# A change to a kernel

A Trainium2 kernel in raw Bass. Each change is traced through the code before it is run; then its result is given, and at the end why.

## The inputs

From the reference program:

~~~python
D_MODEL = 1024
BATCH = 1
SEQ = 1024
DEPTH = 2
DEC_BATCH = 8
DEC_SEQ = 8
PAST_LEN = 2048
PAGE_SIZE = 128
HEAD_DIM = 64
N_HEADS_A = 8
N_KV_A = 2
N_HEADS_B = 8
N_KV_B = 8
N_ATTN_HEADS = N_HEADS_A + N_HEADS_B
WINDOW_A = 128
DILATED_BRANCHES = ((128, 1), (512, 4), (2048, 16))
WINDOW_B = 2048
BLK = 128
POOL_WINDOWS = (2, 4, 8, 16)
N_POOL_GROUPS = 4
POOL_GROUP = D_MODEL // N_POOL_GROUPS
POOL_CTX = 15
D_FF = 4 * D_MODEL
N_ATTN_LAYERS = (DEPTH + 1) // 2
N_POOL_LAYERS = DEPTH // 2
RMS_EPS = 1e-6
NEG = -1e30
Q_A = N_HEADS_A * HEAD_DIM
Q_B = N_HEADS_B * HEAD_DIM
KV_A_W = N_KV_A * HEAD_DIM
KV_B_W = N_KV_B * HEAD_DIM
D_IN = Q_A + Q_B + 2 * KV_A_W + 2 * KV_B_W
D_MIX = Q_A + Q_B
kernel_name = "hybrid_swa_sink_dilated_pool_decoder_step"
_drawn_inputs = setup_inputs
def setup_inputs(seed: int = 0) -> dict:
    key = jax.random.key(seed)
    ks = jax.random.split(key, 16)
    nrm = jax.random.normal
    f32 = jnp.float32
    buf_a = min(WINDOW_A, PAST_LEN)
    buf_b = min(WINDOW_B, PAST_LEN)
    return {
        'x_prompt': nrm(ks[0], (BATCH, SEQ, D_MODEL), f32),
        'x_sample': nrm(ks[1], (DEC_BATCH, DEC_SEQ, D_MODEL), f32),
        'cache_a_k': nrm(ks[2], (N_ATTN_LAYERS, DEC_BATCH, buf_a, N_KV_A, HEAD_DIM), f32),
        'cache_a_v': nrm(ks[3], (N_ATTN_LAYERS, DEC_BATCH, buf_a, N_KV_A, HEAD_DIM), f32),
        'cache_b_k': nrm(ks[4], (N_ATTN_LAYERS, DEC_BATCH, buf_b, N_KV_B, HEAD_DIM), f32),
        'cache_b_v': nrm(ks[5], (N_ATTN_LAYERS, DEC_BATCH, buf_b, N_KV_B, HEAD_DIM), f32),
        'state_pool': nrm(ks[6], (N_POOL_LAYERS, DEC_BATCH, POOL_CTX, D_MODEL), f32),
        'norm_g': 1.0 + 0.05 * nrm(ks[7], (DEPTH, 4, D_MODEL), f32),
        'attn_w_in': nrm(ks[8], (N_ATTN_LAYERS, D_MODEL, D_IN), f32) * D_MODEL ** -0.5,
        'attn_w_out': nrm(ks[9], (N_ATTN_LAYERS, D_MIX, D_MODEL), f32) * D_MIX ** -0.5,
        'attn_sinks': 0.5 * nrm(ks[10], (N_ATTN_LAYERS, N_HEADS_A), f32),
        'pool_w': nrm(ks[11], (N_POOL_LAYERS, N_POOL_GROUPS, POOL_GROUP, POOL_GROUP), f32) * POOL_GROUP ** -0.5,
        'pool_scale': 1.0 + 0.1 * nrm(ks[12], (N_POOL_LAYERS, D_MODEL), f32),
        'mlp_w1': nrm(ks[13], (DEPTH, D_MODEL, D_FF), f32) * D_MODEL ** -0.5,
        'mlp_w2': nrm(ks[14], (DEPTH, D_FF, D_MODEL), f32) * D_FF ** -0.5,
    }
def setup_inputs(seed=0):
    import zlib
    import numpy as np
    out = dict(_drawn_inputs(seed))
    spreads = {}
    factors = {}
    for name, (base, spread) in spreads.items():
        noise = np.random.default_rng([zlib.crc32(name.encode()), seed]).standard_normal(out[name].shape)
        drawn = base * np.exp(spread * noise) if base else spread * noise
        out[name] = __import__('jax').numpy.asarray(drawn.astype(out[name].dtype))
    for name, factor in factors.items():
        out[name] = (out[name] * factor).astype(out[name].dtype)
    return out
~~~

## The kernel

This version passes the check below. Parts that the changes do not touch are left out, as marked.

~~~python
from contextlib import ExitStack
import numpy as np
import concourse.bass as bass
from concourse import mybir
F32 = mybir.dt.float32
F32R = mybir.dt.float32r
ALU = mybir.AluOpType
ACT = mybir.ActivationFunctionType
AX = mybir.AxisListType
P = 128
D = 1024
KT = D // P
# ... lines 13 to 15 left out
NS = NB * NQ
TOK = SEQ + NS
PT = SEQ // P
NT = PT + 1
TOKEN_CHUNKS = ((0, 384), (384, 384), (768, 320))
HD = 64
NH = 8
# ... lines 23 to 35 left out
CT = FAR_TILES + NEAR_TILES
def tile_start(t):
    return t * P if t < PT else TOK - P
def new_columns(t):
    return (slice(t * P, (t + 1) * P), slice(0, P)) if t < PT else (slice(SEQ, TOK), slice(P - NS, P))
def slope(n):
    return 2.0 ** (-8.0 * (n + 1) / 16)
def branch_bias(dist, n):
    count = sum(((dist >= 0) & (dist <= w) & (dist % d == 0)).astype(np.float64) for w, d in BRANCHES)
# ... lines 45 to 47 left out
def shape_constants():
    q = np.arange(P)[:, None]
    prompt_a = np.stack([window_bias(P + q - np.arange(2 * P), h) for h in range(NH)], 1)
    prompt_b = np.stack([branch_bias(SEQ - P + q - np.arange(SEQ), NH + h) for h in range(NH)], 1)
    prompt = np.concatenate([np.maximum(x * 8, NEG).reshape(P, -1) for x in (prompt_a, prompt_b)], 1)
    rows = np.empty((CT, P), np.int64)
    p = np.arange(P)
    for t in range(FAR_TILES):
        rows[t] = 16 * (16 * t + p // 8) + p % 8
    for t in range(NEAR_TILES):
        rows[FAR_TILES + t] = FAR + t * P + p
    sample_b = np.zeros((P, CT * P + NQ))
    sample_a = np.zeros((NH * NQ, P + NQ))
    new = np.arange(NQ)
    for h in range(NH):
        for i in range(NQ):
            sample_b[32 * (h // 2) + NQ * (h % 2) + i] = np.concatenate(
                [branch_bias(PAST + i - rows.ravel(), NH + h), branch_bias(i - new, NH + h)])
            sample_a[NQ * h + i] = np.concatenate([window_bias(P + i - p, h), window_bias(i - new, h)])
    pool = np.zeros((P, 4, 3, P), np.float32)
    pool_own = np.zeros((P, 4, NS), np.float32)
    pool_ctx = np.zeros((NB * CTX, 4, NS), np.float32)
# ... lines 70 to 97 left out
class Core:
    def __init__(self, nc, ctx):
        self.nc, self.ctx = nc, ctx
        self.stage_sems = []
        self.ps = ctx.enter_context(nc.psum_tensor("ps", [P, 8, 512], F32))
# ... lines 103 to 106 left out
    def sb(self, name, shape, dt=F32, ctx=None, side=None):
        return (ctx or self.ctx).enter_context(self.nc.sbuf_tensor(name, shape, dt, side=side))
    def sem(self, name):
        self.stage_sems.append(self.nc.alloc_semaphore(name=name))
        return self.stage_sems[-1]
# ... lines 112 to 119 left out
    def banks(self, first, n, width=512):
        return self.ps[:, first:first + n, :].rearrange("p a b -> p (a b)")[:, 0:n * 512 if width == 512 else width]
    def feature_banks(self, first):
        return self.banks(first, 2).rearrange("p (k c) -> p k c", k=KT)
def token_rows(prompt, sample, t):
    if t < PT:
        return [(slice(0, P), prompt[t * P:(t + 1) * P, :])]
    return [(slice(0, P - NS), prompt[SEQ - (P - NS):SEQ, :]), (slice(P - NS, P), sample[0:NS, :])]
# ... lines 128 to 140 left out
def root(core, pool, ms, rstd, shifted, ready, t):
    nc = core.nc
    col = slice(t, t + 1)
# ... lines 144 to 146 left out
class PostNorm:
# ... lines 148 to 160 left out
    def load(self, sp, src, t, pre=None):
# ... lines 162 to 166 left out
        for rows, piece in token_rows(*src, t):
            sp.dma_start(self.x(t)[rows, :], piece).then_inc(self.x_in[t % n], 16)
    def store(self, sp, dst, t):
        sp.wait_ge(self.added, t + 1)
        for rows, piece in stored_rows(*dst, t):
            sp.dma_start(piece, self.x(t)[rows, :]).then_inc(self.stored[t % len(self.slots)], 16)
# ... lines 173 to 216 left out
class Turned:
    def __init__(self, core, tag, xn, ps, xT_hi, xT_lo):
        self.xn, self.ps, self.xT_hi, self.xT_lo = xn, ps, xT_hi, xT_lo
        self.turned = core.sem(tag + "turned")
        self.hi_done = core.sem(tag + "hi_done")
        self.lo_done = core.sem(tag + "lo_done")
# ... lines 223 to 225 left out
    def turn(self, core, pe, pre, t):
        pe.wait_ge(pre.normed, t + 1)
        n = len(self.ps)
        if t >= n:
            pe.wait_ge(self.lo_done, t - n + 1)
        for k in range(KT):
# ... lines 232 to 234 left out
    def take_hi(self, nc, act, t):
        act.wait_ge(self.turned, t + 1)
        c, new = new_columns(t)
        nc.scalar.activation(self.xT_hi[:, :, c], self.ps[t % len(self.ps)][:, :, new], ACT.Copy).then_inc(self.hi_done, 1)
    def take_lo(self, nc, dve, t):
        dve.wait_ge(self.hi_done, t + 1)
        c, new = new_columns(t)
        nc.vector.tensor_tensor(self.xT_lo[:, :, c], self.ps[t % len(self.ps)][:, :, new],
                                self.xT_hi[:, :, c].bitcast(F32), ALU.subtract).then_inc(self.lo_done, 1)
def in_project(core, x_src, gain, w_in, xT_hi, xT_lo, qT, kaT, kbT, v, outs):
# ... lines 245 to 249 left out
    with ExitStack() as mem:
        raw = core.sb("in_raw", [P, 2, KT, W], F32, mem)
        w_hi = core.sb("in_w_hi", [P, 2, KT, W], F32R, mem)
        w_lo = core.sb("in_w_lo", [P, 2, KT, W], F32R, mem)
# ... lines 254 to 256 left out
        x = qT[:, 0:xs, 0:D]
        xn = qT[:, xs:xs + 2, 0:D]
        x_in = [core.sem(f"in_x_in{s}") for s in range(xs)]
        pre = PreNorm(core, "in_pre_", qT[:, xs + 2, 0:D], qT[:, xs + 3, 0:D])
        tn = Turned(core, "in_x_", xn, [core.feature_banks(2 + 2 * i) for i in range(2)], xT_hi, xT_lo)
        raw_in = [core.sem(f"in_raw_in{s}") for s in range(2)]
        hi_done = core.sem("in_hi_done")
        lo_done = core.sem("in_lo_done")
# ... lines 265 to 272 left out
        def k_store(n, t):
            rows = slice(0, P) if t < PT else slice(P - NS, P)
            if n == 0:
                if t < PT - 1:
                    return None
                return (outs["prompt_a_k"] if t < PT else outs["sample_a_k"])[:, :], rows, slice(0, P)
            c = (n - 1) * W
            dst = outs["prompt_b_k"][t * P:(t + 1) * P, c:c + W] if t < PT else outs["sample_b_k"][:, c:c + W]
            return dst, rows, slice(0, W)
        stored_before = {}
        count = [0] * ks
        for i in range(NK * NT):
            stored_before[i] = count[i % ks]
            count[i % ks] += k_store(i // NT, i % NT) is not None
        arrived = [16 * sum(4 if chunks[j] < 2 else 1 for j in range(n % 2, n + 1, 2)) for n in range(len(chunks))]
        with nc.Block() as block:
            @block.sync
            def _(sp):
                def load_x(t):
                    if t >= xs:
                        sp.wait_ge(pre.normed, t - xs + 1)
                    for rows, src in token_rows(*x_src, t):
                        sp.dma_start(x[rows, t % xs, :], src).then_inc(x_in[t % xs], 16)
                load_x(0)
                sp.dma_start(pre.gain, gain.partition_broadcast(P)).then_inc(pre.gain_in, 16)
                for n, c in enumerate(chunks):
# ... lines 299 to 304 left out
                    if n >= 2:
                        sp.wait_ge(lo_done, n - 1)
# ... lines 307 to 309 left out
                    for j in range(2):
                        for half in range(2):
                            src = half * W + (2 * c + j) * HD
                            dst = (2 * j + half) * HD
                            sp.dma_start(raw[:, n % 2, :, dst:dst + HD],
                                         w_rows[:, :, src:src + HD]).then_inc(raw_in[n % 2], 16)
            @block.gpsimd
            def _(pool):
                pre.root(core, pool, 0)
                pre.root(core, pool, 1)
                for i in range(NK * NT):
# ... lines 321 to 323 left out
                    if (piece := k_store(n, t)) is not None:
                        dst, rows, cols = piece
                        pool.wait_ge(kv_taken, i + 1)
                        pool.dma_start(dst, k_rows[rows, i % ks, cols]).then_inc(k_stored[i % ks], 16)
# ... lines 328 to 337 left out
            def _(act):
                def split(n):
# ... lines 340 to 344 left out
                    nc.scalar.activation(w_hi[:, n % 2], raw[:, n % 2], ACT.Copy).then_inc(hi_done, 1)
# ... lines 346 to 352 left out
                for n in range(NKV):
                    for t in range(NT):
# ... lines 355 to 363 left out
                        if n < NK:
# ... lines 365 to 368 left out
                            op = nc.scalar.activation(k_rows[:, i % ks, :], got, ACT.Copy)
                            if n == 0:
                                op = nc.scalar.activation(v[:, t, 0:P], got[:, P:W], ACT.Copy)
                        else:
                            c = P + (n - NK) * W
                            op = nc.scalar.activation(v[:, t, c:c + W], got, ACT.Copy)
# ... lines 375 to 377 left out
                for m in range(KT):
                    act.wait_ge(q_ready, m + 1)
                    for j, (c, w) in enumerate(TOKEN_CHUNKS):
                        op = nc.scalar.activation(qT[:, m, c:c + w], core.ps[:, 3 * (m % 2) + j, 0:w], ACT.Copy)
# ... lines 382 to 386 left out
            def _(dve):
                def lo(n):
                    dve.wait_ge(hi_done, n + 1)
                    nc.vector.tensor_tensor(w_lo[:, n % 2], raw[:, n % 2], w_hi[:, n % 2].bitcast(F32),
                                            ALU.subtract).then_inc(lo_done, 1)
# ... lines 392 to 396 left out
                lo(0)
# ... lines 398 to 409 left out
                for i in range(NT):
# ... lines 411 to 414 left out
                    if i == 4:
                        lo(1)
# ... lines 417 to 419 left out
                for n in range(NK):
# ... lines 421 to 423 left out
                    lo(n + 2)
                for n in range(NK + 2, len(chunks)):
                    lo(n)
            @block.tensor
            def _(pe):
# ... lines 429 to 439 left out
                for n in range(NKV):
                    pe.wait_ge(lo_done, n + 1)
                    for t in range(NT):
                        i = n * NT + t
                        if n == 0:
                            pe.wait_ge(tn.lo_done, t + 1)
# ... lines 446 to 450 left out
                        for k in range(KT):
                            for a, b in ((xT_hi, w_hi), (xT_hi, w_lo), (xT_lo, w_hi)):
                                last = nc.tensor.matmul(core.ps[:, 6 + i % 2, 0:W], a[:, k, c:c + P], b[:, n % 2, k, :],
                                                        start=(k == 0 and b is w_hi and a is xT_hi),
                                                        stop=(k == KT - 1 and a is xT_lo))
                        last.then_inc(kv_ready, 1)
                        if 1 <= i <= NK * NT:
                            turn(i - 1)
                for m in range(KT):
                    n = NKV + m // 2
                    pe.wait_ge(lo_done, n + 1)
                    if m == 0:
                        pe.wait_ge(kT_taken, NK * NT)
                    if m >= 2:
                        pe.wait_ge(q_taken, m - 1)
                    for k in range(KT):
                        for a, b in ((w_hi, xT_hi), (w_hi, xT_lo), (w_lo, xT_hi)):
                            lhs = a[:, n % 2, k, (m % 2) * P:(m % 2 + 1) * P]
                            for j, (c, w) in enumerate(TOKEN_CHUNKS):
                                last = nc.tensor.matmul(core.ps[:, 3 * (m % 2) + j, 0:w], lhs, b[:, k, c:c + w],
                                                        start=(k == 0 and a is w_hi and b is xT_hi),
                                                        stop=(k == KT - 1 and a is w_lo))
                    last.then_inc(q_ready, 1)
def prompt_attention(core, qT, kaT, kbT, v, prompt_bias, sinks):
    nc = core.nc
    SB = 7
    LAG = 5
    WA, WB = 2 * P, SEQ
    HEADS = 2 * NH
    with ExitStack() as mem:
        bias = core.sb("pa_bias", [P, NH * (WA + WB)], F32, mem)
        bias_a = bias[:, 0:NH * WA].rearrange("p (h c) -> p h c", h=NH)
        bias_b = bias[:, NH * WA:].rearrange("p (h c) -> p h c", h=NH)
# ... lines 484 to 491 stand in the diff
        den = core.sb("pa_den", [P, PT, HEADS], F32, mem)
# ... lines 493 to 499 stand in the diff
        biased = core.sem("pa_biased")
        exped = core.sem("pa_exped")
        rden_ready = core.sem("pa_rden_ready")
        normed = core.sem("pa_normed")
        turned = core.sem("pa_turned")
        copied = [core.sem("pa_copied_act"), core.sem("pa_copied_dve")]
# ... lines 506 to 513 stand in the diff
            return j + 4 * half if j < 4 else 2 * (j - 4) + half
        def first_tile(u):
            i, j, _ = parts_of(u)
            return 0 if j >= 4 else max(0, i - 1)
        def n_tiles(u):
            return u // HEADS + 1 - first_tile(u)
        groups = [(u, g, min(2, n_tiles(u) - g)) for u in range(0, U, 2) for g in range(0, n_tiles(u), 2)]
        of_pair = {}
        for n, (u, _, _) in enumerate(groups):
            of_pair.setdefault(u, []).append(n)
        def groups_at(step):
            u = step - LAG
            mine = of_pair.get(u - u % 2, [])
            cut = (len(mine) + 1) // 2
            return mine[cut:] if u % 2 else mine[:cut]
        STEPS = U + LAG
        def turned_after(u):
            return of_pair[u - u % 2][-1] + 1
        def score_chunks(u):
            w = n_tiles(u) * P
            left = w if w <= 512 else 384 if w <= 768 else 512
            chunks = [(512 - left, 0, left)]
# ... lines 536 to 544 stand in the diff
        def split_pieces(step):
            i, at = step // HEADS, step % HEADS
            if step < 0:
                return [0, 1, 2]
            if at == NH + 1 and i + 1 < PT:
                return [3 * (i + 1), 3 * (i + 1) + 1]
            return [3 * i + 2] if at == 1 and 0 < i < PT else []
        def piece_views(n):
            i, kind = divmod(n, 3)
# ... lines 554 to 566 stand in the diff
                eng.wait_ge(scored, HEADS * (i - 1) + NH * kind)
        with nc.Block() as block:
            @block.sync
            def _(sp):
                sp.dma_start(bias[:, 0:NH * WA], prompt_bias[:, 0:NH * WA]).then_inc(tables_in[0], 16)
                sp.dma_start(sink_b[:], sinks.partition_broadcast(P)).then_inc(tables_in[0], 16)
                table_b = prompt_bias[:, NH * WA:].rearrange("p (h c) -> p h c", h=NH)
                for x, c in ((1, slice(WB - 2 * P, WB)), (2, slice(0, WB - 2 * P))):
# ... lines 575 to 588 stand in the diff
                def high_parts(step):
                    for n in split_pieces(step):
                        wait_for_scores(act, n)
                        for x, hi, lo in piece_views(n):
                            nc.scalar.activation(hi, x, ACT.Copy).then_inc(hi_done, 1)
                def copy(n):
                    _, _, k = groups[n]
                    act.wait_ge(turned, n + 1)
                    if n >= 2:
# ... lines 598 to 606 stand in the diff
                        if copier[n] == 0:
                            copy(n)
                    if step < U:
                        u = step
                        i, j, half = parts_of(u)
                        w = n_tiles(u) * P
                        act.wait_ge(biased, u + 1)
                        d = 2 * j + half
                        row = probs[:, u % SB, 0:w + (j < 4)]
                        nc.scalar.activation(row, row, ACT.Exp, bias=least[:, i, d:d + 1], scale=-1.0,
                                             accum_out=den[:, i, d:d + 1]).then_inc(exped, 1)
                    high_parts(step)
            @block.vector
            def _(dve):
                def take_outputs(u):
# ... lines 622 to 634 stand in the diff
                for step in range(STEPS + 1):
                    if step < U:
                        u = step
                        i, j, half = parts_of(u)
                        h = head(j, half)
                        d = 2 * j + half
                        w = n_tiles(u) * P
                        dve.wait_ge(scored, u + 1)
                        if u >= SB:
                            dve.wait_ge(turned, turned_after(u - SB))
                        if j < 4:
                            table, start = bias_a[:, h, WA - w:], neg_sink[:, h:h + 1]
                            nc.vector.tensor_copy(probs[:, u % SB, w:w + 1], start)
                        else:
                            if i in (0, 2) and d == NH:
                                dve.wait_ge(tables_in[1 + i // 2], 16)
                            table, start = bias_b[:, h, WB - w:], -NEG
                        nc.vector.tensor_tensor_reduce(probs[:, u % SB, 0:w], score_ps(u), table, -0.125, start,
                                                       ALU.add, ALU.min, least[:, i, d:d + 1]).then_inc(biased, 1)
                    if 1 <= step <= U:
                        i, d = divmod(step - 1, HEADS)
                        dve.wait_ge(exped, step)
                        nc.vector.reciprocal(rden[:, i, d:d + 1], den[:, i, d:d + 1]).then_inc(rden_ready, 1)
                    for n in groups_at(step):
                        if copier[n] == 1:
                            dve.wait_ge(turned, n + 1)
                            if n >= 2:
                                dve.wait_ge(multiplied, n - 1)
                            k = groups[n][2]
                            nc.vector.tensor_copy(pT[:, n % 2, 0:2 * k * P],
                                                  core.ps[:, 4 + n % 2, 0:2 * k * P]).then_inc(copied[1], 1)
                    if 1 <= step <= U:
                        dve.wait_ge(rden_ready, step)
                        row = probs[:, (step - 1) % SB, 0:n_tiles(step - 1) * P]
                        nc.vector.tensor_scalar(row, row, rden[:, i, d:d + 1], None, ALU.mult).then_inc(normed, 1)
                    u = step - LAG - 2
                    if u >= 0 and u % NH == NH - 1:
                        take_outputs(u)
                take_outputs(U - 1)
# ... lines 674 to 693 stand in the diff
                        pe.wait_ge(normed, u + 2)
                    if n >= 2:
                        wait_for_copy(n - 2)
                    for half in range(2):
                        for t in range(k):
                            c = (half * k + t) * P
                            last = nc.tensor.transpose(core.ps[:, 4 + n % 2, c:c + P],
                                                       probs[:, (u + half) % SB, (g + t) * P:(g + t + 1) * P],
                                                       core.identity[:])
                    last.then_inc(turned, 1)
                def multiply(n):
                    u, g, k = groups[n]
                    i, j, _ = parts_of(u)
                    if g == 0 and j % 4 == 0 and i > 0:
                        pe.wait_ge(o_taken, 2 * i - 1 + j // 4)
                    wait_for_copy(n)
                    for t in range(k):
                        kt = first_tile(u) + g + t
                        for half in range(2):
                            vc = half * HD if j < 4 else P + (2 * (j - 4) + half) * HD
                            c = (half * k + t) * P
                            last = nc.tensor.matmul(core.ps[half * HD:(half + 1) * HD, 6 + j // 4,
                                                            j % 4 * P:(j % 4 + 1) * P],
                                                    v[:, kt, vc:vc + HD], pT[:, n % 2, c:c + P],
# ... lines 718 to 724 stand in the diff
                        if n >= 1:
                            multiply(n - 1)
                multiply(len(groups) - 1)
def sample_attention(core, qT, kaT, kbT, v, cache, sinks, bias_b, bias_a):
    nc = core.nc
    HQ = NH * NQ
    PAIRS = NH // 2
    W = CT * P
    OWN = W + P
    RING = 3
    with ExitStack() as mem:
        kb = core.sb("sa_kb", [P, CT, 512], F32, mem)
        vb = core.sb("sa_vb", [P, 2, CT, 512], F32, mem)
        ka = core.sb("sa_ka", [P, 2, P], F32, mem)
        va = core.sb("sa_va", [P, 2, P], F32, mem)
        kT = core.sb("sa_kT", [P, CT, PAIRS, P], F32, mem)
        kT_a = core.sb("sa_kT_a", [P, P], F32, mem)
        q_b = core.sb("sa_q_b", [P, NB, PAIRS, 32], F32, mem)
        q_a = core.sb("sa_q_a", [P, NB, HQ], F32, mem)
        table_b = core.sb("sa_table_b", [P, W + NQ], F32, mem)
        table_a = core.sb("sa_table_a", [HQ, P + NQ], F32, mem)
        sink = core.sb("sa_sink", [HQ, 1], F32, mem)
        pb = core.sb("sa_pb", [P, 2, OWN], F32, mem)
        pa = core.sb("sa_pa", [HQ, 2, 2 * P], F32, mem)
        pT = core.sb("sa_pT", [P, CT + 1, P], F32, mem)
        pT_a = core.sb("sa_pT_a", [P, 2, HQ], F32, mem)
        m_cache = core.sb("sa_m_cache", [P, NB, 2], F32, mem)
        m = core.sb("sa_m", [P, NB, 2], F32, mem)
        neg_m = core.sb("sa_neg_m", [P, NB, 2], F32, mem)
        den = core.sb("sa_den", [P, NB, 5], F32, mem)
        den_sum = core.sb("sa_den_sum", [P, NB, 2], F32, mem)
        rden = core.sb("sa_rden", [P, NB, 2], F32, mem)
        o = core.sb("sa_o", [P, 2 * P], F32, mem)
# ... lines 758 to 766 left out
        scored = core.sem("sa_scored")
        cache_biased = core.sem("sa_cache_biased")
        biased = core.sem("sa_biased")
# ... lines 770 to 792 left out
        def copy_entry(copy, n):
            kind, b, x = order[n]
            if kind == "key" and x < CT:
                return copy(kT[:, x], core.ps[:, bank(n), :].rearrange("p (c k) -> p c k", c=PAIRS))
            if kind == "key":
                return copy(kT_a[:], core.ps[:, bank(n), 0:P])
            first, count = PG[x]
            if first is None:
# ... lines 801 to 803 left out
        def wait_for_entry(eng, n):
            kind, b, x = order[n]
            if kind == "key":
                eng.wait_ge(keys_turned, KG * b + x + 1)
                if b >= 1:
                    eng.wait_ge(scored, b)
# ... lines 810 to 813 left out
        score_b = core.banks(4, 3)
        score_a = core.ps[0:HQ, 7, 0:P + NQ]
        with nc.Block() as block:
            @block.sync
            def _(sp):
# ... lines 819 to 841 left out
                for h in range(NH):
# ... lines 843 to 856 left out
            def _(act):
                def copies(kind, b, count):
                    for x in range(count):
                        n = at[kind, b, x]
                        if n % 2 == 0:
                            wait_for_entry(act, n)
                            copy_entry(lambda out, in_: nc.scalar.activation(out, in_, ACT.Copy), n).then_inc(copied[0], 1)
                def exps(b):
                    act.wait_ge(negated, b + 1)
                    own = slice(W + P - NS + b * NQ, W + P - NS + (b + 1) * NQ)
                    own_a = slice(own.start - W + P, own.stop - W + P)
# ... lines 868 to 882 left out
            def _(dve):
                def copies(kind, b, count):
                    for x in range(count):
                        n = at[kind, b, x]
# ... lines 887 to 889 left out
                def softmax(b):
                    x = b % 2
                    own = slice(W + P - NS + b * NQ, W + P - NS + (b + 1) * NQ)
                    own_a = slice(own.start - W + P, own.stop - W + P)
                    dve.wait_ge(scored, b + 1)
# ... lines 895 to 902 left out
                    nc.vector.tensor_tensor_reduce(pb[:, x, own], score_b[:, W:W + NQ], table_b[:, W:W + NQ], 0.125,
                                                   m_cache[:, b, 0:1], ALU.add, ALU.max, m[:, b, 0:1]).then_inc(biased, 1)
                    nc.vector.tensor_tensor_reduce(pa[:, x, own_a], score_a[:, P:P + NQ], table_a[:, P:P + NQ], 0.125,
                                                   m_cache[0:HQ, b, 1:2], ALU.add, ALU.max,
                                                   m[0:HQ, b, 1:2]).then_inc(biased, 1)
                    dve.wait_ge(biased, 2 * (b + 1))
# ... lines 909 to 928 left out
                def o_take(b):
                    dve.wait_ge(o_turned, b + 1)
                    for half in range(2):
                        rows = slice(half * HD, (half + 1) * HD)
                        out = qT[rows, :, SEQ + b * NQ:SEQ + (b + 1) * NQ]
                        got_b = core.ps[rows, 3, 2 * P:3 * P].rearrange("p (c x) -> p c x", c=PAIRS)
                        got_a = core.ps[rows, 3, 3 * P:3 * P + HQ].rearrange("p (s j i) -> p s j i", s=2, j=PAIRS)
                        nc.vector.tensor_copy(out[:, PAIRS:, :], got_b[:, :, half * NQ:(half + 1) * NQ])
                        last = nc.vector.tensor_copy(out[:, 0:PAIRS, :], got_a[:, half])
# ... lines 938 to 941 left out
                for half in range(2):
                    rows = slice(half * HD, (half + 1) * HD)
                    for j in range(PAIRS):
                        c = half * HQ // 2 + j * NQ
                        nc.vector.tensor_copy(q_a[rows, :, c:c + NQ],
                                              qT[rows, j, SEQ:TOK].rearrange("p (b i) -> p b i", b=NB))
                        nc.vector.tensor_copy(q_b[rows, :, j, half * NQ:(half + 1) * NQ],
                                              qT[rows, PAIRS + j, SEQ:TOK].rearrange("p (b i) -> p b i", b=NB)
                                              ).then_inc(q_ready, 1)
                for b in range(NB + 2):
# ... lines 952 to 957 left out
                    if b < NB:
                        if b == 0:
                            dve.wait_ge(tables_in, 16 * (2 + NH))
# ... lines 961 to 966 left out
            def _(pe):
# ... lines 968 to 983 left out
                def score(b):
                    for n in (at["key", b, KG - 1], at["key", b, KG - 2]):
                        pe.wait_ge(*copied_by(n))
                    if b >= 1:
                        pe.wait_ge(biased, 2 * b)
                    own = slice(SEQ + b * NQ, SEQ + (b + 1) * NQ)
# ... lines 990 to 999 left out
                    nc.tensor.matmul(score_a[:, P:P + NQ], q_a[:, b, :], kaT[:, own], start=True,
                                     stop=True).then_inc(scored, 1)
                def turn_probs(b):
                    pe.wait_ge(normed, b + 1)
                    for g, (first, count) in enumerate(PG):
                        n = at["prob", b, g]
                        bank_free(n)
                        for x in range(count):
                            if first is None:
# ... lines 1009 to 1045 left out
def out_project(core, oT, w_out, x_src, x_dst, post_gain, pre_gain, xT_hi, xT_lo):
    nc = core.nc
    with ExitStack() as mem:
        o_hi = core.sb("out_o_hi", [P, 2, KT, P], F32R, mem)
        o_lo = core.sb("out_o_lo", [P, 2, KT, P], F32R, mem)
        w_hi = core.sb("out_w_hi", [P, KT, D], F32R, mem)
        w_lo = core.sb("out_w_lo", [P, KT, D], F32R, mem)
        rows = core.sb("out_rows", [P, 2, D], F32, mem)
        xn = core.sb("out_xn", [P, 2, D], F32, mem)
        gains = core.sb("out_gains", [P, 2, D], F32, mem)
        pn = PostNorm(core, "out_", [rows[:, s, :] for s in range(2)], gains[:, 0, :], core.banks(2, 2))
        pre = PreNorm(core, "out_pre_", gains[:, 1, :], core.banks(2, 2))
# ... lines 1058 to 1064 left out
        def w_pieces(k):
            if k >= KT // 2:
                return [(slice(0, P), w_out[k * P:(k + 1) * P, :])]
            return [(slice(h * HD, (h + 1) * HD), w_out[(k + 4 * h) * HD:(k + 4 * h + 1) * HD, :]) for h in range(2)]
        arrived = [16 * sum(len(w_pieces(j)) for j in range(k % 2, k + 1, 2)) for k in range(KT)]
        def y_of(t):
            return core.banks(4 + 2 * (t % 2), 2)
        def o_tile(t):
            return oT[:, :, tile_start(t):tile_start(t) + P]
        with nc.Block() as block:
            @block.sync
            def _(sp):
                for k in range(KT):
                    if k >= 2:
                        sp.wait_ge(w_lo_done, k - 1)
                    for part, src in w_pieces(k):
                        sp.dma_start(rows[part, k % 2, :], src).then_inc(raw_in[k % 2], 16)
                sp.dma_start(pn.gain, post_gain.partition_broadcast(P)).then_inc(pn.gain_in, 16)
                sp.dma_start(pre.gain, pre_gain.partition_broadcast(P)).then_inc(pre.gain_in, 16)
                sp.wait_ge(w_lo_done, KT)
# ... lines 1085 to 1092 left out
            def _(act):
                def split_o(t):
                    if t >= 2:
                        act.wait_ge(y_ready, t - 1)
                    nc.scalar.activation(o_hi[:, t % 2], o_tile(t), ACT.Copy).then_inc(o_hi_done, 1)
                for k in range(KT):
# ... lines 1099 to 1101 left out
                    nc.scalar.activation(w_hi[:, k, :], rows[:, k % 2, :], ACT.Copy).then_inc(w_hi_done, 1)
# ... lines 1103 to 1121 left out
            def _(dve):
# ... lines 1123 to 1128 left out
                for k in range(KT):
# ... lines 1130 to 1132 left out
                    nc.vector.tensor_tensor(w_lo[:, k, :], rows[:, k % 2, :], w_hi[:, k, :].bitcast(F32),
# ... lines 1134 to 1147 left out
            def _(pe):
                def multiply(t, k):
                    for a, b in ((o_hi, w_hi), (o_hi, w_lo), (o_lo, w_hi)):
                        for n in range(2):
                            last = nc.tensor.matmul(core.ps[:, 4 + 2 * (t % 2) + n, :], a[:, t % 2, k, :],
                                                    b[:, k, n * 512:(n + 1) * 512],
                                                    start=(k == 0 and a is o_hi and b is w_hi),
                                                    stop=(k == KT - 1 and a is o_lo))
                    if k == KT - 1:
                        last.then_inc(y_ready, 1)
                pe.wait_ge(o_lo_done, 2)
                for k in range(KT):
# ... lines 1160 to 1162 left out
                for t in range(2, NT):
                    pe.wait_ge(o_lo_done, t + 1)
                    pe.wait_ge(pn.scaled, t - 1)
                    for k in range(KT):
# ... lines 1167 to 1170 left out
def mlp(core, tag, xT_hi, xT_lo, w1, w2, y, x_src, x_dst, post_gain, pre_gain=None):
    nc = core.nc
    w1_rows = w1.rearrange("(k p) n -> p k n", p=P)
    with ExitStack() as mem:
# ... lines 1175 to 1180 left out
        rows = core.sb(tag + "rows", [P, 4, D], F32, mem, side="right")
        offset = nc.sbuf_top
        w1_hi = nc.alloc_sbuf_tensor_at(tag + "w1_hi", [P, 2, KT, P], F32R, offset=offset)
        w1_lo = nc.alloc_sbuf_tensor_at(tag + "w1_lo", [P, 2, KT, P], F32R, offset=offset + 2 * KT * P * 4)
        raw = core.sb(tag + "raw", [P, 2, D], F32, mem)
        raw_in = [core.sem(f"{tag}raw_in{s}") for s in range(2)]
        hi_done = core.sem(tag + "hi_done")
        lo_done = core.sem(tag + "lo_done")
# ... lines 1189 to 1197 left out
        pn = PostNorm(core, tag, [rows[:, s, :] for s in range(4)], raw[:, 0, :], core.banks(0, 2))
        pre = PreNorm(core, tag + "next_", raw[:, 1, :], core.banks(2, 2)) if pre_gain is not None else None
# ... lines 1200 to 1204 left out
        def raw_view(n):
            r = raw[:, n % 2, :]
            return r if n in (3, 4, 5, 6) else r.rearrange("p (k c) -> p k c", k=KT)
# ... lines 1208 to 1212 left out
        with nc.Block() as block:
            @block.sync
            def _(sp):
                def load(b, n, ahead=0, first=False):
                    if not first:
                        sp.wait_ge(lo_done, b * 8 + (8 * ahead + n - 1))
# ... lines 1219 to 1227 left out
                sp.wait_ge(lo_done, NBLK * 8)
# ... lines 1229 to 1249 left out
            def _(act):
                def split(b, n, ahead=0, first=False):
# ... lines 1252 to 1259 left out
                    nc.scalar.activation(split_into(n)[0], raw_view(n), ACT.Copy).then_inc(hi_done, 1)
# ... lines 1261 to 1302 left out
            def _(dve):
                def split(b, n, ahead=0):
                    dve.wait_ge(hi_done, b * 8 + (8 * ahead + n + 1))
                    hi, lo = split_into(n)
                    nc.vector.tensor_tensor(lo, raw_view(n), hi.bitcast(F32), ALU.subtract).then_inc(lo_done, 1)
# ... lines 1308 to 1352 left out
            def _(pe):
                def up(b, i, ahead=0, first=False):
                    pe.wait_ge(lo_done, b * 8 + (8 * ahead + (8 if i == 3 else i + 1)))
                    if not first:
                        pe.wait_ge(relu_done, b * 12 + (3 * (4 * ahead + i) - 3))
                    for k in range(KT):
                        for a, x in ((w1_hi, xT_hi), (w1_hi, xT_lo), (w1_lo, xT_hi)):
                            for j, (c, w) in enumerate(TOKEN_CHUNKS):
                                mm = nc.tensor.matmul(core.ps[:, 3 * (i % 2) + j, 0:w], a[:, i % 2, k, :],
                                                      x[:, k, c:c + w],
                                                      start=(k == 0 and a is w1_hi and x is xT_hi),
                                                      stop=(k == KT - 1 and a is w1_lo))
                    mm.then_inc(up_ready, 1)
                def down(b, first=False, last=False):
                    pe.wait_ge(lo_done, b * 8 + 7)
# ... lines 1368 to 1371 left out
                    for n, tiles in steps:
                        t, half = n // 2, n % 2
# ... lines 1374 to 1378 left out
                        for k in tiles:
                            for a, w in ((h_hi, w2_hi), (h_hi, w2_lo), (h_lo, w2_hi)):
                                mm = nc.tensor.matmul(core.ps[:, 6 + half, :], a[:, k, s:s + P],
                                                      w[:, k, half * 512:(half + 1) * 512],
                                                      start=(k == 0 and a is h_hi and w is w2_hi),
                                                      stop=(k == FFB - 1 and a is h_lo))
                        if FFB - 1 in tiles:
                            mm.then_inc(part_ready, 1)
# ... lines 1387 to 1400 left out
def pool_mix(core, h, x_src, x_dst, state, pool_w, pool_scale, post_gain, pre_gain, tables, prompt_pool, sample_pool,
             xT_hi, xT_lo):
    nc = core.nc
    with ExitStack() as mem:
        before = core.sb("pm_before", [NB * CTX, D], F32, mem)
# ... lines 1406 to 1408 left out
        w = core.sb("pm_w", [P, KT, 256], F32, mem)
        scale_b = core.sb("pm_scale", [P, D], F32, mem)
        yT = core.sb("pm_yT", [P, KT, TOK], F32, mem)
        z = core.sb("pm_z", [P, 2, D], F32, mem)
        xn = core.sb("pm_xn", [P, 2, D], F32, mem)
        rows = core.sb("pm_rows", [P, 2, D], F32, mem)
        gains = core.sb("pm_gains", [P, 2, D], F32, mem)
        junk = core.sb("pm_junk", [P, D], F32, mem)
        pn = PostNorm(core, "pm_", [rows[:, s, :] for s in range(2)] + [h[:, t, :] for t in range(NT - 2)],
# ... lines 1418 to 1430 left out
        def z_of(t):
            return core.banks(4 + 2 * (t % 2), 2)
        with nc.Block() as block:
# ... lines 1434 to 1467 left out
            def _(act):
                def take_pooled(t):
                    act.wait_ge(pooled, t + 1)
                    c, n = (t * P, P) if t < PT else (SEQ, NS)
                    nc.scalar.activation(yT[:, :, c:c + n], pooled_ps[:, :, 0:n], ACT.Copy).then_inc(yT_ready, 1)
# ... lines 1473 to 1512 left out
            def _(pe):
# ... lines 1514 to 1525 left out
                def pooling(t):
                    if t >= 1:
                        pe.wait_ge(yT_ready, t)
                    for f in range(KT):
                        fc, g = slice(f * P, (f + 1) * P), f // 2
                        if t == 0:
                            parts = [(h[:, 0, fc], band[:, g, 0, :])]
                        elif t < PT:
                            parts = [(h[:, t, fc], band[:, g, 1, :]), (h[HD:, t - 1, fc], band[HD:, g, 2, 0:reach])]
                        else:
                            parts = [(h[:, t, fc], own[:, g, :]), (before[:, fc], ctx[:, g, :])]
                        for j, (lhs, rhs) in enumerate(parts):
                            last = nc.tensor.matmul(pooled_ps[:, f, 0:rhs.shape[-1]], lhs, rhs, start=(j == 0),
# ... lines 1539 to 1550 left out
def build(nc, ins, tables, outs, scratch):
# ... lines 1552 to 1555 left out
    with ExitStack() as ctx:
        core = Core(nc, ctx)
        start(core, tables)
        core.end_stage()
        with ExitStack() as to_mlp0:
            with ExitStack() as attention:
                qT = core.sb("qT", [P, KT, TOK], F32, attention, side="right")
                with ExitStack() as mem:
                    kaT = core.sb("kaT", [P, TOK], F32, mem)
                    kbT = core.sb("kbT", [P, NH // 2, TOK], F32, mem)
                    v = core.sb("v", [P, NT, P + NH * HD], F32, mem)
                    with ExitStack() as inner:
                        xT_hi, xT_lo = (core.sb(n, [P, KT, TOK], F32R, inner) for n in ("a_xT_hi", "a_xT_lo"))
                        in_project(core, (xp, xs), gains[0], ins["attn_w_in"], xT_hi, xT_lo, qT, kaT, kbT, v, outs)
                        core.end_stage()
                    prompt_attention(core, qT, kaT, kbT, v, tables["prompt_bias"], ins["attn_sinks"])
                    core.end_stage()
                    sample_attention(core, qT, kaT, kbT, v, {n: ins["cache_" + n] for n in ("a_k", "a_v", "b_k", "b_v")},
                                     ins["attn_sinks"], tables["sample_bias_b"], tables["sample_bias_a"])
                    core.end_stage()
                xT_hi, xT_lo = (core.sb(n, [P, KT, TOK], F32R, to_mlp0) for n in ("m0_xT_hi", "m0_xT_lo"))
                out_project(core, qT, ins["attn_w_out"], (xp, xs), halves(x1), gains[1], gains[2], xT_hi, xT_lo)
# ... lines 1578 to 1581 left out
        xT_hi, xT_lo = (core.sb(n, [P, KT, TOK], F32R) for n in ("m1_xT_hi", "m1_xT_lo"))
# ... lines 1583 to 1588 left out
def kernel(**inputs):
# ... lines 1590 to 1592 left out
    shapes = {
        "x_prompt": (SEQ, D), "x_sample": (NS, D),
        "cache_a_k": (NB, P, P), "cache_a_v": (NB, P, P),
        "cache_b_k": (NB, PAST, NH * HD), "cache_b_v": (NB, PAST, NH * HD),
        "state_pool": (NB * CTX, D), "norm_g": (8, D), "attn_w_in": (D, 2304), "attn_w_out": (D, D),
        "attn_sinks": (NH,), "pool_w": (D, 256), "pool_scale": (D,),
# ... lines 1599 to 1601 left out
    for name, shape in shapes.items():
        arrays[name] = np.ascontiguousarray(np.asarray(inputs[name]).reshape(shape))
        ins[name] = nc.dram_tensor(name, shape, F32, kind="ExternalInput").ap()
    for name, table in shape_constants().items():
        arrays["table_" + name] = table
        tables[name] = nc.dram_tensor("table_" + name, table.shape, F32, kind="ExternalInput").ap()
    results = {
        "y_prompt": ((SEQ, D), (1, SEQ, D)), "y_sample": ((NS, D), (NB, NQ, D)),
        "prompt_a_k": ((P, P), (1, 1, P, 2, HD)), "prompt_a_v": ((P, P), (1, 1, P, 2, HD)),
        "prompt_b_k": ((SEQ, 512), (1, 1, SEQ, NH, HD)), "prompt_b_v": ((SEQ, 512), (1, 1, SEQ, NH, HD)),
        "prompt_pool": ((CTX, D), (1, 1, CTX, D)),
        "sample_a_k": ((NS, P), (1, NB, NQ, 2, HD)), "sample_a_v": ((NS, P), (1, NB, NQ, 2, HD)),
        "sample_b_k": ((NS, 512), (1, NB, NQ, NH, HD)), "sample_b_v": ((NS, 512), (1, NB, NQ, NH, HD)),
        "sample_pool": ((NB, CTX, D), (1, NB, CTX, D)),
    }
    for name, (shape, _) in results.items():
        outs[name] = nc.dram_tensor("out_" + name, shape, F32, kind="ExternalOutput").ap()
    for name in ("x1", "x2", "x3"):
        scratch[name] = nc.dram_tensor("scratch_" + name, (TOK, D), F32, kind="Internal").ap()
    build(nc, ins, tables, outs, scratch)
    r = run_bass_kernel_spmd(nc, [arrays], core_ids=[0])
    return tuple(r.results[0]["out_" + name].reshape(shape) for name, (_, shape) in results.items())
~~~

## The check

Each version is built for the chip and then run in the instruction-level simulator with its race detector on. The run must end, and the outputs must be finite and agree with the reference within bounds. A version can fail by a data race, a semaphore race, a deadlock, NaN or inf, wrong values, a read of memory that it has not written, or a refusal by the build. The simulator fills memory that was never written with NaN and refuses most reads of bytes that still belong to an earlier tile.

## Change 1, to the kernel above

~~~diff
--- before.py
+++ after.py
@@ -484,8 +484,8 @@
         sink_b = core.sb("pa_sink", [P, NH], F32, mem)
         neg_sink = core.sb("pa_neg_sink", [P, NH], F32, mem)
         k_hi, k_lo = (core.sb(name, [P, 1 + NH // 2, SEQ], F32R, mem) for name in ("pa_k_hi", "pa_k_lo"))
-        q_hi = core.sb("pa_q_hi", [P, HEADS, P], F32R, mem)
-        q_lo = core.sb("pa_q_lo", [P, HEADS, P], F32R, mem)
+        q_hi = core.sb("pa_q_hi", [P, KT, P], F32R, mem)
+        q_lo = core.sb("pa_q_lo", [P, KT, P], F32R, mem)
         probs = core.sb("pa_probs", [P, SB, SEQ], F32, mem)
         pT = core.sb("pa_pT", [P, 2, 4 * P], F32, mem)
         least = core.sb("pa_least", [P, PT, HEADS], F32, mem)
@@ -493,7 +493,6 @@
         rden = den
         tables_in = [core.sem(f"pa_tables_in{x}") for x in range(3)]
         sink_ready = core.sem("pa_sink_ready")
-        q_cleared = core.sem("pa_q_cleared")
         hi_done = core.sem("pa_hi_done")
         lo_done = core.sem("pa_lo_done")
         scored = core.sem("pa_scored")
@@ -506,8 +505,6 @@
         multiplied = core.sem("pa_multiplied")
         o_taken = core.sem("pa_o_taken")
         U = PT * HEADS
-        zeros = probs[:, 0, 0:P]
-        zeros_by_head = zeros.unsqueeze(1).to_broadcast([P, HEADS, P])
         def parts_of(u):
             return u // HEADS, u % HEADS // 2, u % 2
         def head(j, half):
@@ -536,9 +533,15 @@
             if w > left:
                 chunks.append((512, left, w - left))
             return chunks
+        def wide(u):
+            return n_tiles(u) * P > 512
+        def score_banks(u):
+            return core.banks(2 * (u % 2), 2) if wide(u) else core.banks(2 * (u // 2 % 2) + u % 2, 1)
         def score_ps(u):
             c, _, _ = score_chunks(u)[0]
-            return core.banks(2 * (u % 2), 2)[:, c:c + n_tiles(u) * P]
+            return score_banks(u)[:, c:c + n_tiles(u) * P]
+        def biased_before(u):
+            return u if wide(u) or u >= 2 and wide(u - 2) else u - 2
         copier = [int(n % 2 == 1 and u % HEADS >= NH) for n, (u, _, _) in enumerate(groups)]
         def wait_for_copy(n):
             nc.tensor.wait_ge(copied[copier[n]], copier[:n + 1].count(copier[n]))
@@ -554,13 +557,10 @@
             c = slice(i * P, (i + 1) * P)
             if kind == 0:
                 return [(kaT[:, c], k_hi[:, 0, c], k_lo[:, 0, c]), (kbT[:, :, c], k_hi[:, 1:, c], k_lo[:, 1:, c])]
-            views = []
-            for half in range(2):
-                rows = slice(half * HD, (half + 1) * HD)
-                pairs = slice(4 * (kind - 1), 4 * kind)
-                hi, lo = (x[rows].rearrange("p (j s) c -> p j s c", s=2)[:, pairs, half, :] for x in (q_hi, q_lo))
-                views.append((qT[rows, pairs, c], hi, lo))
-            return views
+            pairs = slice(4 * (kind - 1), 4 * kind)
+            return [(qT[:, pairs, c], q_hi[:, pairs, :], q_lo[:, pairs, :])]
+        def lo_pieces(n):
+            return sum(1 + (m % 3 == 0) for m in range(n))
         def wait_for_scores(eng, n):
             i, kind = divmod(n, 3)
             if kind > 0 and i > 0:
@@ -575,14 +575,13 @@
                     sp.dma_start(bias_b[:, :, c], table_b[:, :, c]).then_inc(tables_in[x], 16)
             @block.gpsimd
             def _(pool):
-                pool.wait_ge(q_cleared, 3)
                 for step in range(-1, U):
                     for n in split_pieces(step):
-                        pool.wait_ge(hi_done, 2 * (n + 1))
+                        pool.wait_ge(hi_done, lo_pieces(n + 1))
                         wait_for_scores(pool, n)
                         for x, (src, hi, lo) in enumerate(piece_views(n)):
-                            if 2 * n + x > 0:
-                                pool.wait_ge(lo_done, 2 * n + x)
+                            if lo_pieces(n) + x > 0:
+                                pool.wait_ge(lo_done, lo_pieces(n) + x)
                             nc.gpsimd.tensor_tensor(lo, src, hi.bitcast(F32), ALU.subtract).then_inc(lo_done, 1)
             @block.scalar
             def _(act):
@@ -598,9 +597,6 @@
                         act.wait_ge(multiplied, n - 1)
                     nc.scalar.activation(pT[:, n % 2, 0:2 * k * P], core.ps[:, 4 + n % 2, 0:2 * k * P],
                                          ACT.Copy).then_inc(copied[0], 1)
-                act.wait_ge(q_cleared, 1)
-                nc.scalar.activation(q_lo[:], zeros_by_head, ACT.Copy).then_inc(q_cleared, 1)
-                act.wait_ge(q_cleared, 3)
                 high_parts(-1)
                 for step in range(STEPS):
                     for n in groups_at(step):
@@ -622,13 +618,9 @@
                     i, j, _ = parts_of(u)
                     group = j // 4
                     dve.wait_ge(multiplied, turned_after(u))
-                    dve.wait_ge(lo_done, 2 * (3 * i + 2 + group))
+                    dve.wait_ge(lo_done, lo_pieces(3 * i + 2 + group))
                     nc.vector.tensor_copy(qT[:, 4 * group:4 * group + 4, i * P:(i + 1) * P],
                                           core.ps[:, 6 + group, :].rearrange("p (j c) -> p j c", j=4)).then_inc(o_taken, 1)
-                nc.vector.memset(zeros, 0.0).then_inc(q_cleared, 1)
-                dve.wait_ge(q_cleared, 1)
-                nc.vector.tensor_copy(q_hi[:], zeros_by_head).then_inc(q_cleared, 1)
-                dve.wait_ge(q_cleared, 3)
                 dve.wait_ge(tables_in[0], 32)
                 nc.vector.tensor_scalar(neg_sink[:], sink_b[:], -1.0, None, ALU.mult).then_inc(sink_ready, 1)
                 dve.wait_ge(sink_ready, 1)
@@ -674,20 +666,22 @@
             @block.tensor
             def _(pe):
                 def scores(u):
-                    i, j, half = parts_of(u)
+                    i, j, _ = parts_of(u)
                     if u % NH == 0:
-                        pe.wait_ge(lo_done, 2 * (3 * i + 2 + u // NH % 2))
-                    if u >= 2:
-                        pe.wait_ge(biased, u - 1)
+                        pe.wait_ge(lo_done, lo_pieces(3 * i + 2 + u // NH % 2))
+                    if biased_before(u) > 0:
+                        pe.wait_ge(biased, biased_before(u))
                     k0 = first_tile(u) * P
-                    d = 2 * j + half
-                    k_high, k_low = (k[:, max(0, j - 3), :] for k in (k_hi, k_lo))
-                    for q, k in ((q_hi, k_high), (q_hi, k_low), (q_lo, k_high)):
+                    kv = max(0, j - 3)
+                    for q, k in ((q_hi, k_hi), (q_hi, k_lo), (q_lo, k_hi)):
                         for c, kc, w in score_chunks(u):
-                            last = nc.tensor.matmul(core.banks(2 * (u % 2), 2)[:, c:c + w], q[:, d, :],
-                                                    k[:, k0 + kc:k0 + kc + w], start=(q is q_hi and k is k_high),
-                                                    stop=(q is q_lo))
-                    last.then_inc(scored, 1)
+                            for half in range(2):
+                                rows = slice(half * HD, (half + 1) * HD)
+                                mm = nc.tensor.matmul(score_banks(u + half)[:, c:c + w], q[rows, j, :],
+                                                      k[rows, kv, k0 + kc:k0 + kc + w],
+                                                      start=(q is q_hi and k is k_hi), stop=(q is q_lo))
+                                if q is q_lo and kc + w == n_tiles(u) * P:
+                                    mm.then_inc(scored, 1)
                 def turn(n):
                     u, g, k = groups[n]
                     if g == 0:
@@ -718,7 +712,7 @@
                                                     start=(g + t == 0), stop=(g + t == n_tiles(u) - 1))
                     last.then_inc(multiplied, 1)
                 for step in range(STEPS):
-                    if step < U:
+                    if step < U and step % 2 == 0:
                         scores(step)
                     for n in groups_at(step):
                         turn(n)
~~~

### Trace

1. The diff, hunk by hunk.
 - `pa_q_hi`/`pa_q_lo` go from [P, 16, P] to [P, 8, P]: 4 KiB less per partition each.
 - Semaphore `q_cleared` goes.
 - `zeros` and `zeros_by_head` (a view of probs slot 0) go.
 - `wide`, `score_banks`, `biased_before` are new and map units to PSUM banks 0-3.
 - `piece_views` gives one view for kinds 1 and 2; `lo_pieces` counts views.
 - Pool waits on `hi_done`/`lo_done` use `lo_pieces`.
 - Act and DVE lose the clearing code; `take_outputs` uses `lo_pieces`.
 - `scores(u)` now does units u and u+1 with K=64 slices and two `scored` increments, and is called at even steps only.

2. Does the query layout keep its meaning? Formerly slot d = 2j+half held `qT[rows, j]` in its half of the partitions and zeros elsewhere, times all 128 rows of k. Now `q[rows, j, :]` times `k[rows, kv, ...]` contracts the same 64 nonzero rows. `kv = max(0, j - 3)`: j=0..3 gives 0 (kaT), and j=4..7 gives 1..4 (kbT 0..3). The bias side still uses `head(j, half)` and `least[:, i, d]`. The products are the same, minus zeros.

3. Are all q bytes written before a read? Piece 1 writes pairs 0:4 and piece 2 writes pairs 4:8, on all 128 partitions, so 8 slots are filled. Source `qT[:, pairs, c]` is [128, 4, 128], and so is the destination. Nothing relies on zeros any longer.

4. Counts. `lo_pieces(0..6)` = 0, 2, 3, 4, 6, 7, 8. Act increments `hi_done` once per view, so after piece n the total is `lo_pieces(n+1)`, exactly what Pool awaits. Piece order: step -1 gives 0, 1, 2; step 9 gives 3, 4; step 17 gives 5; step 25 gives 6, 7; the last is 23 at step 113. It never falls back. Pool's own wait, `lo_pieces(n) + x`, equals the increments already made. PE at u=0 awaits `lo_pieces(2)`=3 (pieces 0, 1); at u=8 it awaits 4; at u=16, `lo_pieces(5)`=7 (through piece 4); at u=120, `lo_pieces(24)`=32, the total. `take_outputs` uses the same index, so qT is overwritten only after its split. Act's read of qT is covered too, since each low part waits on its high part.

5. Are q slots reused too early? Piece 4 (i=1, kind 1) waits for `scored` 8, which `scores(6)` reaches with its half-1 matmul, the last reader of pairs 0-3. Piece 5 waits for 16, reached by `scores(14)`. All thresholds are multiples of 8, so an odd count between halves never satisfies one early. The earlier Pool read of q_hi precedes the PE's scores through `lo_done`.

6. Banks. `wide` means over 4 tiles: only j>=4 with i>=4. A narrow even u uses bank 2*(u//2%2) for half 0 and the next for half 1: u=0 takes 0,1; u=2 takes 2,3; u=4 takes 0,1. A wide unit takes 0,1 for half 0 and 2,3 for half 1. A narrow view is `banks(x, 1)` with columns 512-w to 512. A wide w=640 gives chunks (128, 0, 384) and (512, 384, 256); w=1024 gives two of 512. No chunk crosses a bank.

7. Reuse of banks, as a question: does `biased_before` cover the last readers?
 - u=0 and u=2 yield -2 and 0: no wait, on fresh banks.
 - u=4 awaits 2: units 0, 1, the users of banks 0,1.
 - u=72 (i=4, first wide) awaits 72, so all earlier reads are finished.
 - u=74 awaits 74.
 - u=80, narrow after wide, awaits 80.
 - u=82: `wide(80)` is false, so it awaits 80; units 78 and 79, which held 0-3, are biased. Bank 2 is free.
 - u=126 awaits 126.
 Only the DVE `tensor_tensor_reduce` reads these banks, and it increments `biased`. Every case is covered.

8. Row tiles. Half 0 and half 1 start at rows 0 and 64, so they may run concurrently. The Trainium skill's PSUM page calls writes from different row tiles of one tiling mode into one bank × quadrant a collision. Within one call the halves use different banks: (0,1) or (2,3) narrow, {0,1} against {2,3} wide. Between calls, can half 0 enter a bank that half 1 last wrote? Narrow half 0 only uses 0 and 2. At u=72, half 0 writes banks 0 and 1, and bank 1's last user is among the units awaited by `biased`. At u=82, bank 2 was last written by unit 79, also awaited. No overlap remains.

9. Accumulation. `start` holds on the first hi×hi matmul of each chunk and half. The zero region is one bank, and each bank holds just one open chunk, so no group clears another's bits. Half 0 finishes each pass in its own bank.

10. When does `scored` rise? Condition `q is q_lo and kc + w == n_tiles(u) * P` is true only for the last chunk: narrow kc=0, w=all; wide 384+256=640. It fires once per half, two per call, 128 in all. TensorE matmuls complete in program order, by the skill's TensorE page, so half 0's increment covers both its chunks. DVE may then read unit u while half 1 still writes, but in a different bank.

11. Deadlock? At even s, PE awaits at most `biased` s, hence DVE's unit s-1. That unit waits for turns of pair s-8 (s-1-7, even), issued at PE steps s-3 and s-2, before step s. Earlier DVE copies await turns of steps up to s-2, also issued. The turn at step p+5 needs `normed` p+2, reached at DVE step p+2. For u=7, `take_outputs` at DVE step 14 needs multiply of the last group of pair 6, issued at PE step 13 behind the first turn of pair 8; that needs `biased` through step 12's scores only. Odd steps have no score wait. `o_taken` for pair 16 is met by DVE step 14. The Act copy at a step comes before its `biased` wait. No cycle.

12. Removed clearing. DVE now starts with `tables_in[0]` at 32, Act with `high_parts(-1)`, Pool with `hi_done`; every wait on `q_cleared` is removed along with its increments. Probs slot 0 was used as zeros only then; its first write is now unit 0's own, covering 0:w+1 that Exp reads.

13. Legality. Operands start at partitions 0 or 64, both row-tile starts; output spans 128 partitions, N is at most 512, and source dtype is F32R on both sides. `pooling` already uses a 64-row slice from HD, though in fp32; the Trainium skill does not say that float32r bars row tiles. This is a small residual risk.

14. Weighing: no fault is found. The riskiest access is the paired narrow/wide score write, closed by `return u if wide(u) or u >= 2 and wide(u - 2) else u - 2`. The version is forecast to pass; what doubt remains lies in float32r matmuls on 64 rows.

Verdict before the run: it passes the check (chance of passing: 90 in 100).

### Result

The version passed the check. It also gave the right result on a Trainium2 chip.

## Why change 1 passed

A near version deadlocked:

~~~text
DeadlockException: Deadlock detected!
simulate(): machine quiescent with 31 timeline(s) still parked — deadlock:
  core 0 I-2589: parked on SemWait { wait: SyncWait { sync_type: semaphore, id: 104, ant_name: Some("pa_hi_done"), wait_mode: sem_ge_imm, wait_value: Some(22), wait_reg: None }, receive_overhead_ns: 8 }
  core 0 I-2890: parked on SemWait { wait: SyncWait { sync_type: semaphore, id: 107, ant_name: Some("pa_biased"), wait_mode: sem_ge_imm, wait_value: Some(73), wait_reg: None }, receive_overhead_ns: 8 }
[cut]
~~~

From that version to this one:

~~~diff
--- before.py
+++ after.py
@@ -681,5 +681,5 @@
                                                       k[rows, kv, k0 + kc:k0 + kc + w],
                                                       start=(q is q_hi and k is k_hi), stop=(q is q_lo))
-                                if q is q_lo and c + w == score_banks(u).shape[-1]:
+                                if q is q_lo and kc + w == n_tiles(u) * P:
                                     mm.then_inc(scored, 1)
                 def turn(n):
~~~

The place where it could most easily break is the completion signal of the paired `scores`. Each call must raise `scored` once per half, since DVE waits `scored, u + 1`. The line `if q is q_lo and kc + w == n_tiles(u) * P` tests the key columns covered, so it holds only on the last chunk: narrow units have kc = 0 and the whole width, and unit 72 has 384 + 256 = 640.

The near version tested `c + w == score_banks(u).shape[-1]`. That holds for narrow units (512) and for a width of 1024 (512 + 512). For 640 the sums are 128 + 384 = 512 and 512 + 256 = 768, never 1024. Widths 768 and 896 both end at 896 and would fail likewise (not run).

Unit 72 (i = 4, j = 4) is the first wide one, so `scored` stops at 72. DVE then cannot bias unit 72, and the message shows a wait for `pa_biased` 73, which is Act's `act.wait_ge(biased, u + 1)`. The wait for `pa_hi_done` 22 is Pool's: `lo_pieces(16)` = 22, for piece 15, whose high parts Act issues only at step 73. The rule comes from the code: an increment must fire for every unit its waits count.

The trace in hindsight. The forecast was right. Step 10 decided it: it evaluated the condition for narrow units and for 384 + 256 = 640, and counted two increments per call, 128 in all. Steps 7 and 8 close the bank reuse, and step 11 the wait cycle. The pass settles the doubt of step 13: the build accepts the 64-row float32r matmuls, and a Trainium2 chip gave the right result with them.

To carry over. When a semaphore increment moves under a condition inside a chunk loop, evaluate the condition for each chunk layout the loop can produce, including partly filled last banks. Check that it fires exactly once per unit the waits count.
